# A change to a kernel

A Trainium2 kernel in raw Bass. Each change is traced through the code before it is run; then its result is given, and at the end why.

## The inputs

From the reference program:

~~~python
D_MODEL = 1024
BATCH = 1
SEQ = 512
DEPTH = 2
D_RNN = 1024
RNN_BLOCKS = 16
RNN_BLOCK = D_RNN // RNN_BLOCKS
CONV_WIDTH = 4
LRU_C = 8.0
N_HEADS = 16
QK_NOPE = 64
QK_ROPE = 32
V_HEAD = 64
Q_LORA = 384
KV_LORA = 256
ROPE_THETA = 10000.0
Q_BLOCK = 128
D_MIX = N_HEADS * V_HEAD
IN_WIDTH = 2 * D_RNN + Q_LORA + KV_LORA + QK_ROPE + 2 * D_MIX
D_FF = 3 * D_MODEL
FFN_CONV_WIDTH = 3
ALPHA = (2 * DEPTH) ** 0.25
BETA = (8 * DEPTH) ** -0.25
EPS = 1e-6
NEG_INF = -1e30
HY_WIDTH = D_MODEL // 4
HY_GROUPS = 4
ATT_WIDTH = D_MODEL // 2
ATT_HEADS = 4
ATT_HEAD_DIM = ATT_WIDTH // (2 * ATT_HEADS)
POOL_WINDOWS = (2, 4, 8, 16)
POOL_WIDTH = D_MODEL - HY_WIDTH - ATT_WIDTH
POOL_GROUP = POOL_WIDTH // len(POOL_WINDOWS)
IN_WIDTH_2 = 3 * HY_WIDTH + 3 * ATT_WIDTH + POOL_WIDTH
ROPE_THETA_2 = 500000.0
ROPE_DIM = ATT_HEAD_DIM // 4
HY_EMB = 33
HY_BANDS = (HY_EMB - 1) // 2
HY_FILTER_HIDDEN = 64
HY_DECAY_TARGET = 1e-2
HY_FAST_DECAY = 0.3
HY_SLOW_DECAY = 1.5
HY_SHIFT = 0.0
def setup_inputs(seed=0):
    out = dict(first_inputs(seed))
    for name, value in second_inputs(seed + 1).items():
        if name != "x":
            out[name + "_2"] = value
    return out
def setup_inputs(seed=0):
    import zlib
    import numpy as np
    out = dict(_drawn_inputs(seed))
    spreads = {}
    factors = {'gx_b': 8.0,
     'ga_b': 27.099,
     'q_norm_g': 8.0,
     'kv_norm_g': 8.0,
     'ffn_conv_b': 3.672,
     'hy_conv_b_2': 3.948,
     'hy_fb1_2': 6.194,
     'hy_freq1_2': 5.392,
     'hy_fb2_2': 4.656,
     'hy_freq2_2': 5.101,
     'att_lq1_2': 7.924,
     'att_lk1_2': 5.522,
     'att_lk2_2': 11.13,
     'att_subln_g_2': 3.466,
     'pool_b_2': 7.706,
     'pool_scale_2': 4.454,
     'moe_bgc_2': 7.952,
     'moe_bgf_2': 25.298,
     'ple_bg_2': 26.165,
     'att_lq2_2': 4.401}
    for name, (base, spread) in spreads.items():
        noise = np.random.default_rng([zlib.crc32(name.encode()), seed]).standard_normal(out[name].shape)
        drawn = base * np.exp(spread * noise) if base else spread * noise
        out[name] = jnp.asarray(drawn.astype(out[name].dtype))
    for name, factor in factors.items():
        out[name] = (out[name] * factor).astype(out[name].dtype)
    return out
~~~

## The kernel

This version passes the check below. Parts that the changes do not touch are left out, as marked.

~~~python
from contextlib import ExitStack
import numpy as np
import concourse.bass as bass
from concourse import mybir
F32 = mybir.dt.float32
F32R = mybir.dt.float32r
I32 = mybir.dt.int32
ALU = mybir.AluOpType
ACT = mybir.ActivationFunctionType
AXX = mybir.AxisListType.X
ds = bass.ds
P = 128
S = 512
D = 1024
# ... lines 15 to 22 left out
FC = FF // P
# ... lines 24 to 27 left out
SPLIT = 2
# ... lines 29 to 39 left out
DOWN_PER = FC // 8
# ... lines 41 to 59 left out
    at, out = 0, {}
# ... lines 61 to 67 left out
CST, NCST = columns([("ident", P), ("mask", P), ("invf", 1), ("sign", 1)])
class Count:
    def __init__(self, sem):
        self.sem, self.n, self.off = sem, 0, 0
# ... lines 72 to 74 left out
    def now(self):
        return self.off + self.n
    def step(self, eng, ins):
        self.inc(ins)
        eng.wait_ge(self.sem, self.now())
# ... lines 80 to 92 left out
    def at(self, name, kb, shape, dt=F32):
        size = int(np.prod(shape[1:])) * 4
        off = self.base + int(kb * 1024)
        assert off + size <= self.end, (name, off + size - self.end)
        return self.nc.alloc_sbuf_tensor_at(name, shape, dt, offset=off)
class Shared:
    def __init__(self, nc, mem, ps):
        self.ps = ps
# ... lines 101 to 103 left out
        self.wh = mem.at("wh", 48, [P, SPLIT, 8, P], F32R)
        self.wl = mem.at("wl", 56, [P, SPLIT, 8, P], F32R)
# ... lines 106 to 110 left out
        self.cst = mem.at("cst", 204.625, [P, NCST])
# ... lines 112 to 114 left out
def split_unit(g, nc, sem, sh, slot, split_slot, n, apart=None):
# ... lines 116 to 139 left out
        g.wait_ge(sem["unit_done"], n + 1)
# ... lines 141 to 160 left out
def three(nc, out, wh, wl, xh, xl, first, last, **kw):
    nc.tensor.matmul(out, wh, xh, start=first, stop=False, **kw)
    nc.tensor.matmul(out, wh, xl, start=False, stop=False, **kw)
    return nc.tensor.matmul(out, wl, xh, start=False, stop=last, **kw)
def unit_products(pe, nc, sem, sh, xh, xl, bank, n, parity, first=True, last=True, ready=None, order=range(8), apart=None):
    pe.wait_ge(sem["w_split"], n + 1)
    wh, wl = apart or (sh.wh[:, parity, :, :], sh.wl[:, parity, :, :])
# ... lines 168 to 170 left out
        mm = three(nc, bank, wh[:, k, :], wl[:, k, :], xh[:, k, :], xl[:, k, :],
                   first and k == order[0], last and k == order[-1])
    mm.then_inc(sem["unit_done"], 1)
def two_units(pe, nc, sem, sh, xh, xl, banks, n, parity, ready, order=tuple(range(C8)), at_first=1):
# ... lines 175 to 182 left out
                mm.then_inc(sem["unit_done"], 1)
def counts(layer, per_layer):
    def at(name, value):
        return value + layer * per_layer[name]
    return at
def shifted_norm(nc, sem, sh, r, z0, x0, t0, ident, ones_c, ones_d, eps, eps_copy, gain, shift, sqb, sqa, za, tk, of_x):
    ps, z, xh, xl = sh.ps, sh.z, sh.xh, sh.xl
# ... lines 190 to 192 left out
    delta, square, var, std, rstd, part = (tk[:, n, :] for n in range(6))
# ... lines 194 to 314 left out
    ps, z = sh.ps, sh.z
    ps_bias, ps_sums, ps_sq, ps_sq7, ps_delta = ps[:, 7, 256:256 + C8], ps[:, 1, 0:4 * C8], ps[:, 3, 0:4], ps[:, 2, 0:4], ps[:, 4, :]
    delta, square, var, std, rstd, part = (tk[:, n, :] for n in range(6))
# ... lines 318 to 381 left out
    ps, z, xh, xl = sh.ps, sh.z, sh.xh, sh.xl
# ... lines 383 to 388 left out
        V = nc.vector
# ... lines 390 to 418 left out
def first_block(nc, mem, sh, d_x, d_pos, d_cst, d_w, d_gw, d_par, d_par2):
    with ExitStack() as ctx:
        ps, xh, xl = sh.ps, sh.xh, sh.xl
        at = mem.at
# ... lines 423 to 449 left out
        tmp = at("tmp", 196, [P, 2, S])
        rope = at("rope", 200, [P, S])
        pars = [at("par_0", 202, [P, NPAR1]), at("par_1", 205.6875, [P, NPAR1])]
        cst, ones_d, eps, par2, tk, apart_next = sh.cst, sh.ones_d, sh.eps, sh.par2, sh.tk, sh.apart
# ... lines 454 to 473 left out
        sem, sem_range = sems(nc, ctx, names)
# ... lines 475 to 478 left out
        def col(layer, name, k=0):
            return one(pars[layer], k + PAR1[name][0])
        SCORE_BANK, SCORE_AT = (0, 0, 1, 2), (0, P, 0, 0)
        PB_AT = (7 * P, 8 * P, 4 * P, 0)
# ... lines 483 to 500 left out
        ident = cst[:, CST["ident"][0]:CST["ident"][0] + P]
# ... lines 502 to 510 left out
        with nc.Block() as block:
# ... lines 512 to 583 left out
            def _(pe):
                pe.sem_inc(sem["unit_done"], SPLIT)
                for layer in range(DEPTH):
# ... lines 587 to 610 left out
                    def values(c):
                        n = U_V + c
                        pe.wait_ge(sem["w_split"], at("w_split", n + 1))
                        for t in range(4):
# ... lines 615 to 619 left out
                            for k in range(KVC):
                                wh, wl = (w[:, n % 2, 4 * k:4 * k + 4, :].rearrange("p a b -> p (a b)") for w in (sh.wh, sh.wl))
                                mm = three(nc, ps[:, v_bank(t), :], lat_h[:, k, tok], lat_l[:, k, tok], wh, wl,
                                           k == 0, k == KVC - 1)
                            mm.then_inc(sem["unit_done" if t == 3 else "v_mm"], 1)
# ... lines 625 to 646 left out
                        mm.then_inc(sem["unit_done" if half else "q_mm"], 1)
# ... lines 648 to 660 left out
                            mm.then_inc(sem["unit_done"], 1)
# ... lines 662 to 685 left out
                    def weigh(p):
                        pe.wait_ge(sem["pt_ready"], at("pt_ready", 6 * p + 6))
                        for j in range(4):
                            for i in range(2):
                                h = 2 * p + i
                                mm = nc.tensor.matmul(ps[64 * i:64 * i + 64, 5, j * P:S], vals[:, j, h * VH:h * VH + VH],
                                                      pt[:, i, PT_KEYS[j]:PT_KEYS[j] + (4 - j) * P], start=(j == 0), stop=(j == 3),
                                                      skip_group_check=True)
# ... lines 694 to 776 left out
                    for m in range(C8):
                        if m >= 4:
                            pe.wait_ge(sem["z_ready"], at("z_ready", C8 + m - 3))
                        for q in range(DOWN_PER):
                            if m == 0:
                                pe.wait_ge(sem["ff_done"], at("ff_done", HEAD + FC * (q + 1) // DOWN_PER))
                            unit(ps[:, m % 4, :], U_DOWN + m * DOWN_PER + q, (m * DOWN_PER + q) % 2,
                                 hid_h[:, q * 8:q * 8 + 8, :], hid_l[:, q * 8:q * 8 + 8, :],
                                 first=q == 0, last=q == DOWN_PER - 1)
# ... lines 786 to 808 left out
                        act.wait_ge(sem["unit_done"], at("unit_done", SPLIT + u + 1))
# ... lines 810 to 834 left out
                        act.wait_ge(sem["unit_done"], at("unit_done", SPLIT + U_X + m + 1))
# ... lines 836 to 852 left out
                                act.wait_ge(sem["unit_done"], at("unit_done", SPLIT + U_V + c + 1))
# ... lines 854 to 861 left out
                        act.wait_ge(sem["unit_done"], at("unit_done", SPLIT + g_unit(m) + 1))
# ... lines 863 to 865 left out
                            act.wait_ge(sem["unit_done"], at("unit_done", SPLIT + qk_unit(h // 2) + 1))
# ... lines 867 to 905 left out
                        act.wait_ge(sem["unit_done"], at("unit_done", SPLIT + gate_unit(p, 0) + 1))
                        nc.scalar.activation(tb[:, :], ps[:, 6, :], ACT.Tanh, scale=0.5).then_inc(sem["gb_sig"], 1)
                        evac_pt(h + 1)
                        act.wait_ge(sem["unit_done"], at("unit_done", SPLIT + gate_unit(p, 1) + 1))
# ... lines 910 to 925 left out
                                act.wait_ge(sem["unit_done"], at("unit_done", SPLIT + f * 2 + (U_UP + half + 1)))
# ... lines 927 to 942 left out
            def _(dve):
# ... lines 944 to 956 left out
                ang, n, r = angles[upper, 0, :], angles[upper, 1, :], angles[upper, 2, :]
# ... lines 958 to 966 left out
                for layer in range(DEPTH):
# ... lines 968 to 1063 left out
                            dve.wait_ge(sem["unit_done"], at("unit_done", SPLIT + qk_unit(h // 2) + 1))
# ... lines 1065 to 1091 left out
                    def normalise_rows(h):
# ... lines 1093 to 1095 left out
                        for b in ORDER:
                            rows = pb[:, h % 2, PB_AT[b]:PB_AT[b] + (b + 1) * P]
# ... lines 1098 to 1143 left out
                    def do(ins):
                        step.step(dve, ins)
# ... lines 1146 to 1150 left out
                            dve.wait_ge(sem["unit_done"], at("unit_done", SPLIT + u0 + (m + 1) * per_tile))
# ... lines 1152 to 1178 left out
HW, AW, PW = D // 4, D // 2, D // 4
AHEADS = 4
HYC, AC, PC = HW // P, AW // P, PW // P
LN_EPS = 1e-5
FH = 64
FEMB = 33
EXPERTS, GROUPS, DE = 16, 4, 256
# ... lines 1186 to 1191 stand in the diff
ROWS_E = EXPERTS * P
# ... lines 1193 to 1199 left out
V_QK = V_POOL + PC
# ... lines 1201 to 1209 stand in the diff
PAR2, NPAR2 = columns([("hw", 9 * HYC), ("hb", 3 * HYC), ("fb1", 1), ("fr1", 1), ("fb2", 1), ("fr2", 1),
                       ("bias", HYC), ("lq1", 1), ("lq2", 1), ("lk1", 1), ("lk2", 1), ("lam0", 1), ("lam1", 1),
                       ("sub_g", 1), ("pool_b", PC), ("pool_s", PC), ("in_g", C8), ("in_b", C8), ("ln1_g", C8),
                       ("ln1_b", C8), ("ple_b", C8), ("rbias", 20), ("fw1", FH), ("fw2", FH), ("fw3", 2 * HW),
                       ("poolw", PC * P), ("router", C8 * 20)])
CST2, NCST2 = columns([("ident", P), ("out_g", C8), ("out_b", C8)])
RT, NRT = columns([("tri", P), ("iota", P), ("base", EXPERTS), ("over", EXPERTS), ("tile", TILES), ("tok", 8),
                   ("spare", TILES - EXPERTS), ("first", 4)])
TAB, NTAB = columns([("z", S), ("win", 4 * HW), ("trig", 2 * S), ("icnt", PC * S)])
# ... lines 1219 to 1222 left out
PER2 = {"w_split": U2, "unit_done": U2, "z_ready": C8, "x_ready": 2 * C8, "xa_ready": 2 * C8, "par_in2": 16, "tab_in": 32,
# ... lines 1224 to 1231 stand in the diff
        "picks": 1, "rank_mm": 1, "slot_mm": 1, "slots": 1, "spare_ready": 1, "idx_ready": 1, "half_ready2": 1, "xrow_mm": 8,
# ... lines 1233 to 1240 left out
def second_block(nc, mem, sh, sems_before, d_cst, d_tab, d_w, first_unit, d_par, d_p, d_pw, d_rt, d_eu, d_ed, xrows, ypicks, out):
    with ExitStack() as ctx:
        ps, z, xh, xl = sh.ps, sh.z, sh.xh, sh.xl
        at_ = mem.at
# ... lines 1245 to 1249 left out
        win = at_("win", 76, [P, 4, HW])
        hy = at_("hy", 80, [P, 3 * HYC, S])
# ... lines 1252 to 1257 left out
        icnt = at_("icnt", 132, [P, PC, S])
        emb = at_("emb", 136, [P, S])
# ... lines 1260 to 1268 stand in the diff
        spec = at_("spec", 172, [P, 8, S])
# ... lines 1270 to 1310 left out
        fold = at_("fold", 165, [P, 20])
# ... lines 1312 to 1314 left out
        hid = at_("hid", 192, [P, 2, S])
        tmp = at_("tmp2", 196, [P, 2, S])
        cst = at_("cst2", 204.625, [P, NCST2])
# ... lines 1318 to 1320 left out
        lamt = at_("lamt", 207, [P, 8])
# ... lines 1322 to 1325 left out
        za = at_("za2", 154, [P, S])
# ... lines 1327 to 1333 stand in the diff
                 "rt_in", "xrow_mm", "xrow_evac", "xrow_out", "xg_in0", "xg_in1", "xgt_mm", "xgt_lo", "xgt_hi",
# ... lines 1335 to 1337 left out
        sem, sem_range = sems(nc, ctx, names)
        def chunk(t, k):
            return t[:, k, :] if isinstance(k, int) else t[:, ds(k, 1), :]
        def col(name, k=0, n=1, rows=P):
            at_ = PAR2[name][0] + k
            return par[0:rows, at_:at_ + n]
        def con(name, k=0, n=None):
            at_, w = CST2[name]
            return cst[:, at_ + k:at_ + k + (w if n is None else n)]
        ident = con("ident")
        def turn_bank(j):
# ... lines 1349 to 1359 stand in the diff
        LAST_FIRST = (6, 7, 0, 1, 2, 3, 4, 5)
        entry = entry_norm(nc, sem, sh, sh.cst[:, 0:P], par, PAR2["in_g"][0], PAR2["in_b"][0], tk1)
        norms = [shifted_norm(nc, sem, sh, layer, (1 + layer) * C8, (1 + 2 * layer) * C8, layer * C8, ident, ones_c[:, :], ones_d[:, :],
                              eps[:, 0:1], eps[:, 2:3], lambda k: col("ln1_g", k), lambda k: col("ln1_b", k),
                              sqb, sqa[:, :], za[:, :], tk1, False) for layer in range(DEPTH)]
        nc.all_engine_barrier(sems_to_clear=range(min(sem_range.start, sems_before.start), max(sem_range.stop, sems_before.stop)))
        with nc.Block() as block:
            @block.sync
            def _(sp):
                for layer in range(DEPTH):
# ... lines 1370 to 1375 left out
                    sp.dma_start(icnt[:, :, :], d_tab[:, a:a + w].rearrange("p (a n) -> p a n", a=PC)).then_inc(sem["tab_in"], 16)
                    def load_up(j):
                        b, row = j % EW_BUFS, layer * ROWS_E + j * P
                        sp.dma_start(ew[:, b, 0:EW_UP], d_eu[row:row + P, :]).then_inc(sem[f"ew_up{b}"], 16)
                    def load_down(j):
                        b, row = j % EW_BUFS, layer * ROWS_E + j * P
# ... lines 1382 to 1389 left out
                    sp.wait_ge(sem["s_mm2"], at("s_mm2", 4 * AHEADS))
                    load_ple(early_p[:, :, :], early_w[:, :, :].rearrange("p a b -> p (a b)"), 0)
                    stream_units(sp, sem, sh.ring, d_w, first_unit, layer * U2 + V_OUT + 2, layer * U2 + V_PLEG)
                    sp.wait_ge(sem["unit_done"], at("unit_done", SPLIT + V_PLEG))
# ... lines 1394 to 1418 left out
                    for c in range(4):
                        for q in range(2):
                            row = (4 * q + c) * P
                            sp.dma_start(yg[:, 2 * c + q, :], ypicks[row:row + P, :]).then_inc(sem[f"yg_in{c}"], 16)
# ... lines 1423 to 1428 left out
            def _(g):
# ... lines 1430 to 1434 left out
                for layer in range(DEPTH):
                    at = counts(layer, PER2)
# ... lines 1437 to 1459 stand in the diff
                    split_apart(g, nc, sem, sh, u0 + V_OUT + SPLIT, apart_out)
                    split = u0 + V_OUT + 1 + SPLIT
                    for m in range(C8 - 1):
                        upto = u0 + V_OUT + m + 1 + SPLIT
# ... lines 1464 to 1526 left out
            def _(pe):
                pe.sem_inc(sem["unit_done"], SPLIT)
                for layer in range(DEPTH):
                    at = counts(layer, PER2)
                    T = nc.tensor
                    def unit(bank, n, parity, rh=xh, rl=xl, **kw):
                        unit_products(pe, nc, sem, sh, rh, rl, bank, at("w_split", n), parity, **kw)
                    def flat(w, n, half):
                        return w[:, n % 2, half * 4:half * 4 + 4, :].rearrange("p a b -> p (a b)")
                    if layer == 0:
                        entry[0](pe)
                    two_units(pe, nc, sem, sh, xh, xl, (ps[:, 6, :], ps[:, 7, :]), at("w_split", V_POOL), 0, at("x_ready", 0),
                              **({"order": LAST_FIRST, "at_first": 2} if layer else {}))
# ... lines 1540 to 1546 stand in the diff
                            pe.wait_ge(sem["cos_done"], at("cos_done", n - 3))
                        unit(ps[:, n % 4, :], V_QK + n, n % 2, apart=apart if n == 0 else None)
                        if n == 0:
                            pe.wait_ge(sem["par_in2"], at("par_in2", 16))
                            pe.wait_ge(sem["tab_in"], at("tab_in", 32))
                            pe.wait_ge(sem["pool_in"], at("pool_in", PC))
                            T.matmul(ps[0:FH, 6, :], col("fw1", 0, FH, FEMB), emb[0:FEMB, :],
                                     start=True, stop=True).then_inc(sem["f_mm"], 1)
                            pe.wait_ge(sem["lam_prod"], at("lam_prod", 1))
                            pe.wait_ge(sem["consts"], 2)
                            pe.wait_ge(sem["cst_in2"], 16)
                            T.matmul(ps[:, 7, 0:2], ones[:, :], lamt[:, 0:2], start=True, stop=True).then_inc(sem["lam_mm"], 1)
                        if n == 3:
                            pe.wait_ge(sem["sine"], at("sine", 1))
                            pe.wait_ge(sem["lam_exp"], at("lam_exp", 1))
# ... lines 1562 to 1568 left out
                    for q in range(AC):
# ... lines 1570 to 1579 left out
                        mm.then_inc(sem["unit_done"], 1)
                    def hyena_unit(j):
# ... lines 1582 to 1587 left out
                        if j >= HY_EARLY:
                            pe.wait_ge(sem["spec_evac"], at("spec_evac", 2 * NF - 5 + j))
                        unit(ps[:, 6 + j % 2, :], hy_unit(j), hy_unit(j) % 2)
                    def values_out():
# ... lines 1592 to 1626 stand in the diff
                        if n >= 2:
                            pe.wait_ge(sem["p_ready2"], at("p_ready2", 2 * (n - 1)))
# ... lines 1629 to 1636 left out
                        mm.then_inc(sem["s_mm2"], 1)
                    def turn(n):
# ... lines 1639 to 1641 left out
                        else:
                            pe.wait_ge(sem["pool_done"], at("pool_done", PC))
# ... lines 1644 to 1675 left out
                        pe.wait_ge(sem["pool_y"], at("pool_y", n + 1))
                        T.matmul(ps[:, 4 + n, :], col("poolw", n * P, P), pacc[:, n, 0:S], start=True, stop=True
                                 ).then_inc(sem["poolm_mm"], 1)
# ... lines 1679 to 1706 left out
                                mm.then_inc(sem["unit_done"], 1)
# ... lines 1708 to 1711 left out
                    pe.wait_ge(sem["hy_done"], at("hy_done", 1))
                    out_pair((0,))
                    turn_out(AHEADS - 1)
                    pe.wait_ge(sem["hy_done"], at("hy_done", 2))
# ... lines 1716 to 1798 left out
                    def expert_up(j):
# ... lines 1800 to 1802 left out
                        for u in range(UP_PARTS):
# ... lines 1804 to 1807 left out
                            for i in range(2):
                                k, part = 2 * u + i, slice(i * S, i * S + S)
# ... lines 1810 to 1859 left out
            def _(act):
                for layer in range(DEPTH):
# ... lines 1862 to 1872 left out
                        act.wait_ge(sem["unit_done"], at("unit_done", SPLIT + hy_unit(j) + 1))
# ... lines 1874 to 1880 left out
                        act.wait_ge(sem["unit_done"], at("unit_done", SPLIT + V_POOL + n + 1))
                        A(pool[:, n, PADW:PADW + S], ps[:, 6 + n, :], ACT.Copy).then_inc(sem["pool_in"], 1)
                    for n in range(2 * AC):
                        act.wait_ge(sem["unit_done"], at("unit_done", SPLIT + V_QK + n + 1))
                        A(qk[:, n, :], ps[:, n % 4, :], ACT.Copy, scale=0.125 if n < AC else 1.0).then_inc(sem["proj_evac2"], 1)
                        if n == 1:
                            act.wait_ge(sem["lam_mm"], at("lam_mm", 1))
                            A(lamt[:, 2:4], ps[:, 7, 0:2], ACT.Exp).then_inc(sem["lam_exp"], 1)
# ... lines 1889 to 1892 left out
                    def stack_high(h):
# ... lines 1894 to 1897 left out
                        if h == 3:
                            act.wait_ge(sem["st_lo"], at("st_lo", 3))
                            act.wait_ge(sem["s_mm2"], at("s_mm2", 4))
# ... lines 1901 to 1905 left out
                        A(kb[64:P, :], qk[64:P, AC + h, :], ACT.Copy).then_inc(sem["st_hi"], 1)
# ... lines 1907 to 1909 left out
                    act.wait_ge(sem["unit_done"], at("unit_done", SPLIT + V_V + AC))
                    for t in range(4):
# ... lines 1912 to 1923 stand in the diff
                          ).then_inc(sem["vt_hi"], 1)
# ... lines 1925 to 1932 left out
                    def evac_at(n):
# ... lines 1934 to 1936 left out
                        A(att[:, n % 2, :], ps[:, 4, :], ACT.Copy).then_inc(sem["at_ready"], 1)
                    def head_out(n):
# ... lines 1939 to 1943 left out
                        A(osb[:, h % 2, b, :], ps[:, 5, 0:P], ACT.Copy, scale=r).then_inc(sem["o_sc"], 1)
# ... lines 1945 to 1950 left out
                        if n == 3:
                            act.wait_ge(sem["norm_raw"], at("norm_raw", 1))
                            A(lamt[:, 6:8], lamt[:, 6:8], ACT.Sqrt, bias=eps[:, 1:2]).then_inc(sem["norm_std"], 1)
                    hy_tile(0)
                    act.wait_ge(sem["norm_mm"], at("norm_mm", 1))
                    A(lamt[:, 6:8], ps[:, 7, 0:2], ACT.Copy).then_inc(sem["norm_raw"], 1)
# ... lines 1957 to 1959 left out
                    for n in range(4 * AHEADS):
                        evac_at(n)
                        if n + 2 < 4 * AHEADS:
# ... lines 1963 to 1965 left out
                        if n == VT_AT:
# ... lines 1967 to 1978 stand in the diff
                    for m in range(C8):
# ... lines 1980 to 1982 left out
                        if m == 2:
                            act.wait_ge(sem["p_in"], at("p_in", 32))
                            A(early_ph[:, :, :], early_p[:, :, :], ACT.Copy, scale=0.5).then_inc(sem["pt_hi"], 1)
                            A(early_wh[:, :, :], early_w[:, :, :], ACT.Copy).then_inc(sem["pt_hi"], 1)
                    def ple_evac(m):
                        act.wait_ge(sem["pq_mm"], at("pq_mm", m + 1))
                        A(spec[:, m, :], ps[:, PLE_BANK[m], :], ACT.Copy).then_inc(sem["pq_evac"], 1)
# ... lines 1990 to 1995 left out
                    A(pT_h[:, :, :], pT[:, :, :], ACT.Copy, scale=0.5).then_inc(sem["pt_hi"], 1)
                    A(late_wh[:, :, :], late_w[:, :, :], ACT.Copy).then_inc(sem["pt_hi"], 1)
# ... lines 1998 to 2006 left out
                        act.wait_ge(sem["unit_done"], at("unit_done", SPLIT + V_PLEG + m + 1))
# ... lines 2008 to 2069 left out
                    for i, k in enumerate(LAST_FIRST):
                        if i % 4 == 0:
                            act.wait_ge(sem["xt_mm"], at("xt_mm", 7 + i // 4))
                        if layer + 1 < DEPTH:
                            g_, b_ = col("in_g", k), col("in_b", k)
                            A(xh[:, k, :], ps[:, k, :], ACT.Identity, scale=g_, bias=b_)
                        else:
                            g_, b_ = con("out_g", k, 1), con("out_b", k, 1)
# ... lines 2078 to 2080 left out
            def _(dve):
                step = Count(sem["dve_step2"])
                dve.sem_inc(sem["z_ready"], C8)
                for layer in range(DEPTH):
                    at = counts(layer, PER2)
                    V = nc.vector
                    def do(ins):
                        step.step(dve, ins)
# ... lines 2089 to 2116 left out
                    def pooling(n):
# ... lines 2118 to 2120 left out
                        for half in range(2):
# ... lines 2122 to 2127 left out
                            rows = slice(64 * half, 64 * half + 64)
                            do(V.tensor_tensor(pacc[rows, n, 0:S], cur[rows, lo:lo + S], icnt[rows, n, :], ALU.mult))
                        V.tensor_tensor(pacc[:, n, 0:S], pacc[:, n, 0:S], src[:, PADW:PADW + S], ALU.subtract
                                        ).then_inc(sem["pool_y"], 1)
# ... lines 2132 to 2159 left out
                            dve.wait_ge(sem["lam_exp"], at("lam_exp", 1))
# ... lines 2161 to 2172 left out
                            dve.wait_ge(sem["s_mm2"], at("s_mm2", 4))
# ... lines 2174 to 2184 left out
                    for w, op in ((0, ALU.add), (2, ALU.subtract)):
                        cols = slice(w * HW, w * HW + HW)
# ... lines 2187 to 2189 left out
                    def values_low(c):
                        dve.wait_ge(sem["vt_hi"], at("vt_hi", c + 1))
                        cols = slice(HW + c * P, HW + c * P + P)
                        V.tensor_tensor(rhs3_l[:, :, cols], ps[:, 6 + c, :].rearrange("p (t e) -> p t e", e=P), rhs3_h[:, :, cols],
                                        ALU.subtract).then_inc(sem["vt_ready"], 1)
                    def pool_out(n):
                        dve.wait_ge(sem["poolm_mm"], at("poolm_mm", n + 1))
                        do(V.tensor_scalar(tmp[:, n, :], ps[:, 4 + n, :], col("pool_b", n), col("pool_s", n), ALU.add, ALU.mult))
                        split(tmp[:, n, :], mix_h[:, HYC + AC + n, :], mix_l[:, HYC + AC + n, :], "pool_done")
                    def row_max(n):
                        dve.wait_ge(sem["s_mm2"], at("s_mm2", n + 1))
                        V.reduce_max(small[:, n % 2, 2:4], ps[:, 2 * (n % 2):2 * (n % 2) + 2, :], AXX, negate=True
                                     ).then_inc(sem["nmax2"], 1)
                    def difference(n):
                        dve.wait_ge(sem["p_ready2"], at("p_ready2", 2 * n + 2))
                        sm, r = small[:, n % 2, :], recips(n)
                        do(V.reciprocal(r, sm[:, 4:6]))
# ... lines 2207 to 2212 stand in the diff
                        V.tensor_tensor(osb[:, h % 2, :, :], osb[:, h % 2, :, :],
                                        headv[:, h % 2, 4:8].unsqueeze(2).to_broadcast([P, 4, P]), ALU.mult
                                        ).then_inc(sem["o_nrm"], 1)
                    def att_out(h):
                        dve.wait_ge(sem["ot_mm"], at("ot_mm", h + 1))
                        V.tensor_scalar(tmp[:, h % 2, :], ps[:, 4, :], lamt[:, 5:6], None, ALU.mult).then_inc(sem["ot_taken"], 1)
                        dve.wait_ge(sem["ot_taken"], at("ot_taken", h + 1))
                        split(tmp[:, h % 2, :], mix_h[:, HYC + h, :], mix_l[:, HYC + h, :], "att_done")
                    def hyena_out():
                        dve.wait_ge(sem["att_done"], at("att_done", AHEADS - 1))
# ... lines 2223 to 2229 stand in the diff
                    stack_low(2)
# ... lines 2231 to 2233 left out
                    for n in range(PC):
# ... lines 2235 to 2238 left out
                    for n in range(4 * AHEADS):
# ... lines 2240 to 2251 left out
                        if n == VT_AT:
                            values_low(0)
                            values_low(1)
                        if n == 5:
                            dve.wait_ge(sem["norm_std"], at("norm_std", 1))
# ... lines 2257 to 2262 stand in the diff
                    att_out(AHEADS - 1)
                    do(V.memset(router[:, :, 20:32], 0.0))
                    do(V.tensor_tensor(fold[:, :], ident[:, 0:20], ident[:, 32:52], ALU.add))
                    for g in (64, 96):
                        do(V.tensor_tensor(fold[:, :], fold[:, :], ident[:, g:g + 20], ALU.add))
                    V.tensor_copy(router[:, :, 0:20], col("router", 0, C8 * 20).rearrange("p (k n) -> p k n", n=20)
                                  ).then_inc(sem["router_ready"], 1)
                    norm = norms[layer][1]
                    for m in range(C8):
                        if m == 4:
# ... lines 2273 to 2276 left out
                            V.tensor_tensor(early_wl[:, :, :], early_w[:, :, :], early_wh[:, :, :], ALU.subtract).then_inc(sem["pt_lo"], 1)
                        norm.before(dve, do, m)
                        dve.wait_ge(sem["unit_done"], at("unit_done", SPLIT + V_OUT + m + 1))
                        norm.add(dve, do, m, ps[:, (m + 2) % 4, :])
                    norm.normalise(dve, do)
                    V.tensor_scalar(half_b[:, :], col("ple_b", 0, C8), 0.5, None, ALU.mult).then_inc(sem["half_ready2"], 1)
# ... lines 2283 to 2302 left out
                        do(V.tensor_tensor(oh, oh, con_rt("first").unsqueeze(1).to_broadcast([P, 4, 4]), ALU.mult))
# ... lines 2304 to 2381 left out
                    for q in range(2):
                        part = slice(4 * q, 4 * q + 4)
# ... lines 2384 to 2487 left out
        ps = ctx.enter_context(nc.psum_tensor("ps", [P, 8, S], F32))
        mem = Memory(nc)
        sh = Shared(nc, mem, ps)
# ... lines 2491 to 2506 left out
def _first_layout(a):
    out = {}
    w1, gw, par = [], [], []
    for l in range(DEPTH):
# ... lines 2511 to 2539 left out
        up = _units(a["w_up"][l]).reshape(2, FC, P, 1024).transpose(1, 0, 2, 3).reshape(2 * FC, P, 1024)
        w1 += [up, _units(a["w_down"][l])]
        par.append(np.concatenate([_cols(a[n][l]) for n in (
            "conv_w", "conv_b", "gx_b", "ga_b", "lru_lambda", "q_norm_g", "kv_norm_g", "ln1_g", "ln1_b", "ln2_g",
            "ln2_b", "ffn_conv_w", "ffn_conv_b")], 1))
# ... lines 2545 to 2549 left out
    cst = np.zeros((P, NCST), np.float32)
    cst[:, :P] = np.eye(P)
    cst[:, P:2 * P] = np.where(np.arange(P)[None, :] > np.arange(P)[:, None], -1e30, 0.0)
    half = ROPE // 2
# ... lines 2554 to 2557 left out
def _rows(v, rows=P):
    v = np.asarray(v, np.float32)
    v = v.reshape(v.shape[0], -1)
    return np.concatenate([v, np.zeros((P - v.shape[0], v.shape[1]), np.float32)], 0)
def _wide_units(w):
# ... lines 2563 to 2574 stand in the diff
    cos, sin = np.ones((P, S)), np.zeros((P, S))
    inv = (500000.0 ** (-np.arange(0, rd, 2) / rd)).astype(np.float32)
    a = (t.astype(np.float32)[None, :] * inv[:, None]).astype(np.float64)
    for c in (0, 64):
        for i in range(rd // 2):
            for r, sign in ((c + i, -1.0), (c + i + rd // 2, 1.0)):
                cos[r], sin[r] = np.cos(a[i]), sign * np.sin(a[i])
    cst["trig"] = np.concatenate([cos, sin], 1)
    tt = np.linspace(0.0, 1.0, S, dtype=np.float32)
    wp = (np.float32(2 * np.pi) * t.astype(np.float32) / np.float32(S)).astype(np.float32)
    bands = np.linspace(1e-4, (FEMB - 1) // 2 - 1, (FEMB - 1) // 2, dtype=np.float32)
    za = (wp[:, None] * bands[None, :]).astype(np.float64)
# ... lines 2587 to 2593 stand in the diff
        icnt[64 * (g % 2):64 * (g % 2) + 64, g // 2] = 1.0 / (hi - lo + 1)
    cst["icnt"] = icnt.reshape(P, PC * S)
    return dft, idft, cst
def _second_layout(a):
    out = {}
    dft, idft, cst = _tables()
# ... lines 2600 to 2603 left out
    for l in range(DEPTH):
# ... lines 2605 to 2614 left out
        up = np.concatenate([a["moe_w1_2"][l], a["moe_w3_2"][l]], -1).reshape(EXPERTS, C8, P, 2 * DE).transpose(0, 2, 1, 3)
        down = a["moe_w2_2"][l].reshape(EXPERTS, EC, P, D).transpose(0, 2, 1, 3)
# ... lines 2617 to 2643 left out
        par.append(np.concatenate([parts[n] for n in PAR2], 1))
# ... lines 2645 to 2656 left out
def _layout(inputs):
    a = {k: np.asarray(v) for k, v in inputs.items()}
    first, second = _first_layout(a), _second_layout(a)
# ... lines 2660 to 2674 left out
~~~

## The check

Each version is built for the chip and then run in the instruction-level simulator with its race detector on. The run must end, and the outputs must be finite and agree with the reference within bounds. A version can fail by a data race, a semaphore race, a deadlock, NaN or inf, wrong values, a read of memory that it has not written, or a refusal by the build. The simulator fills memory that was never written with NaN and refuses most reads of bytes that still belong to an earlier tile.

## Change 1, to the kernel above

~~~diff
--- before.py
+++ after.py
@@ -1186,6 +1186,7 @@
 EC = DE // P
 PLE = 256
 NF = S // P
+NG = NF // 2
 TILES = EXPERTS + 7
 EW_UP, EW_DOWN = C8 * 2 * DE, EC * D
 EW_BUFS = 3
@@ -1201,9 +1202,9 @@
 V_V = V_QK + 2 * AC
 V_HYA = V_V + AC
 V_DFT = V_HYA + HY_EARLY
-V_HYB = V_DFT + NF
+V_HYB = V_DFT + NG
 V_IDFT = V_HYB + 3 * HYC - HY_EARLY
-V_OUT = V_IDFT + NF
+V_OUT = V_IDFT + NG
 V_PLEG = V_OUT + C8
 U2 = V_PLEG + C8
 PLE_EARLY = 4
@@ -1224,8 +1225,8 @@
         "trig_in": 32, "p_in": 64, "pq_mm": C8, "pq_evac": PLE_EARLY, "rt_in": 16, "proj_evac2": 2 * AC, "cos_done": 2 * AC, "ot_taken": AHEADS, "hy_tap": 3 * HYC, "hy_ready": 3 * HYC, "hy_v": HYC,
         "f_mm": 2, "angle": 2, "sine": 2, "filt_mm": 4, "kf_win": 4, "kf_done": 2, "sqk": 1,
         "norm_mm": 1, "norm_raw": 1, "norm_std": 1, "qk_ready": 2 * AC, "st_hi": AHEADS, "st_lo": AHEADS, "v_ready2": 4, "pool_in": PC, "pool_zero": 1,
-        "pool_y": PC, "poolm_mm": PC, "pool_done": PC, "vt_mm": HYC, "vt_hi": HYC, "vt_ready": HYC, "dft_mm": NF,
-        "spec_evac": 2 * NF, "ys_ready": 2, "hy_done": HYC, "lam_prod": 1, "lam_mm": 1, "lam_exp": 1, "s_mm2": 4 * AHEADS,
+        "pool_y": PC, "poolm_mm": PC, "pool_done": PC, "vt_mm": HYC, "vt_hi": HYC, "vt_ready": HYC, "dft_mm": 3 * NG, "even_out": NF,
+        "spec_evac": 2 * NF, "ys_ready": NG, "hy_done": HYC, "lam_prod": 1, "lam_mm": 1, "lam_exp": 1, "s_mm2": 4 * AHEADS,
         "nmax2": 4 * AHEADS, "p_ready2": 8 * AHEADS, "a_ready2": 4 * AHEADS, "t_mm2": 4 * AHEADS, "at_ready": 4 * AHEADS,
         "o_mm2": 4 * AHEADS, "o_sc": 4 * AHEADS, "o_sq": 4 * AHEADS, "o_std": AHEADS, "o_nrm": AHEADS, "ot_mm": AHEADS,
         "att_done": AHEADS, "router_ready": 1, "logit_mm": 1, "logits": 1, "route_mm": 1, "r_max": 2, "r_exp": 2,
@@ -1260,9 +1261,9 @@
         rhs3_h = at_("rhs3_h", 148, [P, 4, 3 * HW], F32R)
         rhs3_l = at_("rhs3_l", 160, [P, 4, 3 * HW], F32R)
         ys_h = at_("ys_h", 148, [P, 2 * NF, HW], F32R)
-        ytmp = at_("ytmp", 156, [P, NF, HW])
+        folded = at_("folded", 156, [P, NF, HW])
         ys_l = at_("ys_l", 160, [P, 2 * NF, HW], F32R)
-        yfull = at_("yfull", 168, [P, NF, HW])
+        yfull = [at_("yfull0", 188, [P, 2, 2, HW]), at_("yfull1", 168, [P, 2, 2, HW])]
         pool = at_("pool", 172, [P, PC, S + 2 * PADW])
         pacc = at_("pacc", 176.25, [P, PC, S + 2 * PADW])
         pw = at_("pw", 180.5, [P, 2, S + 2 * PADW])
@@ -1327,7 +1328,7 @@
         names = (STREAM_SEMS + LN_SEMS + SHIFT_SEMS + ["par_in2", "cst_in2", "tab_in", "trig_in", "p_in", "proj_evac2", "cos_done", "ot_taken", "hy_tap",
                  "hy_ready", "hy_v", "f_mm", "angle", "sine", "filt_mm", "kf_win", "kf_done",
                  "sqk", "norm_mm", "norm_raw", "norm_std", "qk_ready", "st_hi", "st_lo", "v_ready2", "pool_in", "pool_zero", "pool_step", "pool_y",
-                 "poolm_mm", "pool_done", "vt_mm", "vt_hi", "vt_ready", "dft_mm", "spec_evac", "ys_ready",
+                 "poolm_mm", "pool_done", "vt_mm", "vt_hi", "vt_ready", "dft_mm", "even_out", "spec_evac", "ys_ready",
                  "hy_done", "lam_prod", "lam_mm", "lam_exp", "s_mm2", "nmax2", "p_ready2", "a_ready2",
                  "t_mm2", "at_ready", "o_mm2", "o_sc", "o_sq", "o_std", "o_nrm", "ot_mm", "att_done", "dve_step2",
                  "router_ready", "logit_mm", "logits", "route_mm", "r_max", "r_exp", "picks", "rank_mm", "slot_mm", "slots", "spare_ready", "idx_ready", "half_ready2",
@@ -1349,11 +1350,14 @@
             return 0 if j else 4
         def hy_unit(j):
             return V_HYA + j if j < HY_EARLY else V_HYB + j - HY_EARLY
+        def tokens(t):
+            first = t // 2 + 2 * P * (t % 2)
+            return slice(first, first + 2 * P - 1, 2)
         def recips(n):
             at_ = 8 + n % 4 * 2
             return headv[:, n // 4 % 2, at_:at_ + 2]
         HY_AT = {0: 2, 1: 3, 7: 4, 8: 5}
-        DFT_AT, VT_AT, IDFT_AT = (3, 4, 5, 6), 2, (12, 13, 13, 14)
+        DFT_AT, VT_AT, IDFT_AT = (3, 4, 5, 6), 2, (12, 13)
         ROWS_AT, RANK_AT, LIST_AT = {2: (1, 2), 3: (3, 4), 4: (5, 6), 5: (7,)}, 3, 6
         NEXT_AT = (10, 12)
         PLE_BANK, PLE_FILL = (3, 2, 7, 3), {0: (0,), 1: (1,), 2: range(2, 2 * PLE_EARLY)}
@@ -1437,23 +1441,36 @@
                     nc.gpsimd.memset(pool[:, :, :], 0.0).then_inc(sem["pool_zero"], 1)
                     if layer == 0:
                         entry[3](g)
-                    def spectra_product():
+                    def spectra_product(q):
                         G = nc.gpsimd
-                        g.wait_ge(sem["spec_evac"], at("spec_evac", 2 * NF))
-                        kr, vr = spec[:, 0:NF, 0:HW], spec[:, 0:NF, HW:2 * HW]
-                        vs, ks = spec[:, NF:2 * NF, 0:HW], spec[:, NF:2 * NF, HW:2 * HW]
-                        y = yfull[:, :, :]
+                        g.wait_ge(sem["spec_evac"], at("spec_evac", NF * (q + 1)))
+                        kr, vr = spec[:, NF * q:NF * q + 2, 0:HW], spec[:, NF * q:NF * q + 2, HW:2 * HW]
+                        vs, ks = spec[:, NF * q + 2:NF * q + 4, 0:HW], spec[:, NF * q + 2:NF * q + 4, HW:2 * HW]
+                        part_product = hid[:, 1, :].rearrange("p (a b) -> p a b", b=HW)
                         for part, (a, b, op) in enumerate(((kr, ks, ALU.subtract), (ks, kr, ALU.add))):
-                            rows = slice(part * NF, part * NF + NF)
+                            y = yfull[q][:, part, :, :]
                             step.step(g, G.tensor_tensor(y, vr, a, ALU.mult))
-                            step.step(g, G.tensor_tensor(ytmp[:, :, :], vs, b, ALU.mult))
-                            step.step(g, G.tensor_tensor(y, y, ytmp[:, :, :], op))
-                            step.step(g, G.tensor_scalar(ys_h[:, rows, :], y, 1.0, 0.0, ALU.mult, ALU.add))
-                            G.tensor_tensor(ys_l[:, rows, :], y, ys_h[:, rows, :], ALU.subtract).then_inc(sem["ys_ready"], 1)
-                            g.wait_ge(sem["ys_ready"], at("ys_ready", part + 1))
+                            step.step(g, G.tensor_tensor(part_product, vs, b, ALU.mult))
+                            step.step(g, G.tensor_tensor(y, y, part_product, op))
+                    def fold(q):
+                        G = nc.gpsimd
+                        for part in range(2):
+                            up, down = yfull[q][:, part, 0, :], yfull[q][:, part, 1, :]
+                            for parity in range(2):
+                                G.tensor_tensor(folded[:, 2 * part + parity, :], up, down, ALU.subtract if part != parity else ALU.add
+                                                ).then_inc(step.sem, 1)
+                                step.n += 1
+                        g.wait_ge(step.sem, step.now())
+                        rows = slice(q, 2 * NF, 2)
+                        step.step(g, G.tensor_scalar(ys_h[:, rows, :], folded[:, :, :], 1.0, 0.0, ALU.mult, ALU.add))
+                        G.tensor_tensor(ys_l[:, rows, :], folded[:, :, :], ys_h[:, rows, :], ALU.subtract).then_inc(sem["ys_ready"], 1)
+                        g.wait_ge(sem["ys_ready"], at("ys_ready", q + 1))
                     u0 = layer * U2
                     split_units(g, nc, sem, sh, u0 + SPLIT + 1, u0 + V_IDFT)
-                    spectra_product()
+                    for q in range(NG):
+                        spectra_product(q)
+                    for q in range(NG):
+                        fold(q)
                     split = u0 + V_IDFT
                     norm = norms[layer][3]
                     split_units(g, nc, sem, sh, split, u0 + V_OUT + SPLIT)
@@ -1540,7 +1557,7 @@
                     def filters(t):
                         if t >= 2:
                             pe.wait_ge(sem["kf_win"], at("kf_win", t - 1))
-                        T.matmul(ps[:, 6 + t % 2, :], hid[0:FH, 1, t * P:t * P + P], col("fw3", 0, 2 * HW, FH),
+                        T.matmul(ps[:, 6 + t % 2, :], hid[0:FH, 1, tokens(t)], col("fw3", 0, 2 * HW, FH),
                                  start=True, stop=True).then_inc(sem["filt_mm"], 1)
                     for n in range(2 * AC):
                         if n >= 4:
@@ -1592,35 +1609,37 @@
                         pe.wait_ge(sem["hy_v"], at("hy_v", HYC))
                         for c in range(HYC):
                             for t in range(4):
-                                mm = T.transpose(ps[:, 6 + c, t * P:t * P + P], hy[:, 4 + c, t * P:t * P + P], ident)
+                                mm = T.transpose(ps[:, 6 + c, t * P:t * P + P], hy[:, 4 + c, tokens(t)], ident)
                             mm.then_inc(sem["vt_mm"], 1)
                     def spectra(n):
-                        u = V_DFT + n // 2
+                        q, part, parity = n // 4, n // 2 % 2, n % 2
+                        u = V_DFT + q
                         if n == 0:
                             pe.wait_ge(sem["kf_done"], at("kf_done", 2))
                             pe.wait_ge(sem["vt_ready"], at("vt_ready", HYC))
-                        if n % 2 == 0:
+                        if n % 4 == 0:
                             pe.wait_ge(sem["w_split"], at("w_split", u + 1))
                         if n >= 2:
-                            pe.wait_ge(sem["spec_evac"], at("spec_evac", n - 1))
-                        cols = slice(0, 2 * HW) if n < NF else slice(HW, 3 * HW)
-                        for t in range(4):
-                            b_ = (n % 2) * 4 + t
-                            mm = three(nc, ps[:, 6 + n % 2, :], sh.wh[:, u % 2, b_, :], sh.wl[:, u % 2, b_, :],
-                                       rhs3_h[:, t, cols], rhs3_l[:, t, cols], t == 0, t == 3)
-                        mm.then_inc(sem["dft_mm" if n % 2 == 0 else "unit_done"], 1)
+                            pe.wait_ge(sem["spec_evac"], at("spec_evac", n // 2 * 2))
+                        cols = slice(HW, 3 * HW) if part else slice(0, 2 * HW)
+                        for half in range(2):
+                            b_, t = 4 * part + 2 * parity + half, 2 * parity + half
+                            mm = three(nc, ps[:, 6 + parity, :], sh.wh[:, u % 2, b_, :], sh.wl[:, u % 2, b_, :],
+                                       rhs3_h[:, t, cols], rhs3_l[:, t, cols], half == 0, half == 1)
+                        mm.then_inc(sem["unit_done" if n % 4 == 3 else "dft_mm"], 1)
                     def inverse(q):
                         n = V_IDFT + q
                         if q == 0:
-                            pe.wait_ge(sem["ys_ready"], at("ys_ready", 2))
+                            pe.wait_ge(sem["ys_ready"], at("ys_ready", NG))
                             pe.wait_ge(sem["hy_ready"], at("hy_ready", 3 * HYC))
                         pe.wait_ge(sem["w_split"], at("w_split", n + 1))
-                        for kk in range(2):
-                            f = 2 * q + kk
+                        for i in range(NF):
+                            row = i // 2 * NF + 2 * q + i % 2
+                            wh, wl = (w[:, n % 2, 2 * i:2 * i + 2, :].rearrange("p a b -> p (a b)") for w in (sh.wh, sh.wl))
                             for c in range(HYC):
                                 ch = slice(c * P, c * P + P)
-                                mm = three(nc, ps[:, 6 + c, :], ys_h[:, f, ch], ys_l[:, f, ch], flat(sh.wh, n, kk),
-                                           flat(sh.wl, n, kk), f == 0, f == 7, skip_group_check=True)
+                                mm = three(nc, ps[:, 6 + c, q * 2 * P:(q + 1) * 2 * P], ys_h[:, row, ch], ys_l[:, row, ch], wh, wl,
+                                           i == 0, i == NF - 1, skip_group_check=True)
                         mm.then_inc(sem["unit_done"], 1)
                     def scores(n):
                         h, b = n // 4, n % 4
@@ -1912,12 +1931,9 @@
                         A(v4[:, t, :], ps[:, t, :], ACT.Copy).then_inc(sem["v_ready2"], 1)
                     act.wait_ge(sem["kf_done"], at("kf_done", 2))
                     A(filt[:, :, :, :], filt[:, :, :, :], ACT.Square).then_inc(sem["sqk"], 1)
-                    def spectra_out(n):
-                        if n % 2:
-                            act.wait_ge(sem["unit_done"], at("unit_done", SPLIT + V_DFT + n // 2 + 1))
-                        else:
-                            act.wait_ge(sem["dft_mm"], at("dft_mm", n // 2 + 1))
-                        A(spec[:, n, :], ps[:, 6 + n % 2, :], ACT.Copy).then_inc(sem["spec_evac"], 1)
+                    def even_out(m):
+                        act.wait_ge(sem["dft_mm"], at("dft_mm", m // 2 * 3 + m % 2 * 2 + 1))
+                        A(spec[:, 2 * m + 1, :], ps[:, 6, :], ACT.Copy).then_inc(sem["even_out"], 1)
                     def values_high(c):
                         act.wait_ge(sem["vt_mm"], at("vt_mm", c + 1))
                         A(rhs3_h[:, :, HW + c * P:HW + c * P + P], ps[:, 6 + c, :].rearrange("p (t e) -> p t e", e=P), ACT.Copy
@@ -1967,12 +1983,10 @@
                             values_high(0)
                             values_high(1)
                         if n in DFT_AT:
-                            spectra_out(2 * (n - DFT_AT[0]))
+                            even_out(n - DFT_AT[0])
                         head_out(n)
                         if n == 2:
                             stack_high(3)
-                        if n in DFT_AT:
-                            spectra_out(2 * (n - DFT_AT[0]) + 1)
                     norm = norms[layer][2]
                     norm.residual(act, 0)
                     norm.root_there(act)
@@ -2207,6 +2221,19 @@
                         do(V.tensor_scalar(sm[:, 8:9], r[:, 1:2], sm[:, 4:5], lamt[:, 4:5], ALU.mult, ALU.mult))
                         V.scalar_tensor_tensor(pexp[:, n % 2, 0, :], pexp[:, n % 2, 1, :], sm[:, 8:9], pexp[:, n % 2, 0, :],
                                                ALU.mult, ALU.add).then_inc(sem["a_ready2"], 1)
+                    def spectra_out(m):
+                        q, part = m // 2, m % 2
+                        if part:
+                            dve.wait_ge(sem["unit_done"], at("unit_done", SPLIT + V_DFT + q + 1))
+                        else:
+                            dve.wait_ge(sem["dft_mm"], at("dft_mm", 3 * q + 2))
+                        dve.wait_ge(sem["even_out"], at("even_out", m + 1))
+                        even, odd = spec[:, 2 * m + 1, :], ps[:, 7, :]
+                        V.tensor_tensor(spec[:, 2 * m, :], even, odd, ALU.add).then_inc(sem["spec_evac"], 1)
+                        dve.wait_ge(sem["spec_evac"], at("spec_evac", 2 * m + 1))
+                        if part:
+                            even, odd = odd, even
+                        V.tensor_tensor(spec[:, 2 * m + 1, :], even, odd, ALU.subtract).then_inc(sem["spec_evac"], 1)
                     def norm_out(h):
                         dve.wait_ge(sem["o_std"], at("o_std", h + 1))
                         do(V.reciprocal(headv[:, h % 2, 4:8], headv[:, h % 2, 4:8]))
@@ -2223,7 +2250,9 @@
                         dve.wait_ge(sem["unit_done"], at("unit_done", SPLIT + V_OUT))
                         for c in range(HYC):
                             do(V.tensor_scalar(tmp[:, c, :], hy[:, 4 + c, :], col("bias", c), None, ALU.mult))
-                            do(V.scalar_tensor_tensor(tmp[:, c, :], ps[:, 6 + c, :], lamt[:, 6 + c:7 + c], tmp[:, c, :], ALU.mult, ALU.add))
+                            natural = tmp[:, c, :].rearrange("p (t o) -> p t o", o=2)
+                            do(V.scalar_tensor_tensor(natural, ps[:, 6 + c, :].rearrange("p (o t) -> p t o", o=2), lamt[:, 6 + c:7 + c], natural,
+                                                      ALU.mult, ALU.add))
                             do(V.tensor_tensor(tmp[:, c, :], tmp[:, c, :], hy[:, c, :], ALU.mult))
                             split(tmp[:, c, :], mix_h[:, c, :], mix_l[:, c, :], "hy_done")
                         dve.wait_ge(sem["hy_done"], at("hy_done", HYC))
@@ -2257,6 +2286,8 @@
                             do(V.reciprocal(lamt[:, 6:8], lamt[:, 6:8]))
                         if n >= 6 and n % 4 == 2:
                             att_out((n - 6) // 4)
+                        if n in DFT_AT:
+                            spectra_out(n - DFT_AT[0])
                         if n == IDFT_AT[-1]:
                             hyena_out()
                     norm_out(AHEADS - 1)
@@ -2563,12 +2594,11 @@
     return w.reshape(-1, 2, P, S).transpose(0, 2, 1, 3).reshape(-1, P, 2 * S)
 def _tables():
     t = np.arange(S)
-    f = np.arange(S) + 0.5
+    f = np.arange(S // 2) + 0.5
     ang = 2 * np.pi * np.outer(t, f) / (2 * S)
-    fwd = np.concatenate([np.cos(ang), np.sin(ang)], 1)
-    b = fwd.reshape(4, P, 2 * NF, P).transpose(2, 1, 0, 3)
-    dft = b.reshape(NF, 2, P, 4 * P).transpose(0, 2, 1, 3).reshape(NF, P, 8 * P)
-    idft = _wide_units(np.concatenate([np.cos(ang).T, np.sin(ang).T], 0) / S)
+    both = np.stack([np.cos(ang), np.sin(ang)]).reshape(2, 2, P, 2, NG, P)
+    dft = both.transpose(4, 2, 0, 3, 1, 5).reshape(NG, P, 8 * P)
+    idft = both.reshape(2, 2 * P, 2, NG, P).transpose(2, 4, 0, 3, 1).reshape(NG, P, 8 * P) * 2 / S
     cst = {}
     cst["ident"] = np.eye(P)
     rd = 64 // 4
@@ -2587,7 +2617,7 @@
     cst["z"] = _rows(np.concatenate([tt[:, None], np.cos(za), -np.sin(za)], 1).T)
     deltas = np.linspace(np.log(1e-2) / 1.5, np.log(1e-2) / 0.3, HW)
     win = np.exp(-tt.astype(np.float64)[:, None] * np.abs(deltas)[None, :])
-    cst["win"] = win.reshape(4, P, HW).transpose(1, 0, 2).reshape(P, 4 * HW)
+    cst["win"] = win.reshape(2, P, 2, HW).transpose(2, 0, 1, 3).reshape(4, P, HW).transpose(1, 0, 2).reshape(P, 4 * HW)
     icnt = np.zeros((P, PC, S))
     for g, w in enumerate((2, 4, 8, 16)):
         lo, hi = np.clip(t - w // 2, 0, S - 1), np.clip(t + w // 2 - 1, 0, S - 1)
~~~

### Trace

1. Hunks in order.
- `NG = NF // 2` = 2. `V_HYB`, `V_OUT` and later unit numbers fall by 2 and then 4.
- `PER2`: `dft_mm` 6, new `even_out` 4, `ys_ready` 2.
- Buffers: `ytmp` becomes `folded` (156 KiB). `yfull` becomes two 4 KiB buffers, at 188 and 168.
- `even_out` joins the semaphore names.
- `tokens(t)` is added, and `IDFT_AT` goes from (12, 13, 13, 14) to (12, 13).
- GpSimd: product per q, then `fold(q)`.
- PE: `filters`, `values_out`, `spectra` (banks 6/7) and `inverse` are rewritten.
- ACT: `even_out(m)` replaces `spectra_out`.
- DVE: new `spectra_out(m)`; `hyena_out` reads PSUM through an (o t) view.
- Loop: `spectra_out` is placed before the `hyena_out` test.
- Tables: half the frequencies, `* 2 / S`, `win` in parity order.

2. Token order. `tokens(t)` starts at t//2 + 256*(t%2): 0, 256, 1, 257, with step 2 and 128 entries. Slot t = 2*parity + half then holds token 256*half + 2*p + parity. The table reshape (2, 2, P, 2, NG, P) of `both` reads part, half, p, parity, block, f: 2*2*128*2*2*128 = 262144 = 2*512*256. Transpose (4,2,0,3,1,5) gives block 4*part + 2*parity + half, which is `b_`. `win` is reshaped (half, p, parity) and transposed to (parity, half, p), so it agrees too.

3. `dft_mm` counts. Only n = 3 and 7 increment `unit_done`, so n = 0,1,2,4,5,6 bring `dft_mm` to 1..6. `even_out(m)` waits for m//2*3 + m%2*2 + 1 = 1, 3, 4, 6, which are n = 0, 2, 4, 6. `spectra_out` waits for 2 and 5 (n = 1, 5), or for `unit_done` at V_DFT+q+1 (n = 3, 7). Every count meets its producer. `spec_evac` reaches 8 and `even_out` reaches 4, as in `PER2`.

4. Can PE overwrite bank 6 or 7 too soon? Spectra 2 waits for `spec_evac` 2, spectra 4 for 4 and spectra 6 for 6. The DVE gives these after its own `even_out` wait and after both of its reads of bank 7. ACT reads bank 6 and DVE bank 7, which are different banks. Each DVE op has one PSUM input, as the Trainium skill's PSUM page requires. The late Hyena units wait for 2*NF - 5 + j. If `HY_EARLY` is 4 (its line is left out), j = 4 waits for 7, by which time `even_out(3)` has read bank 6, and j = 5 waits for 8. Those uses are ordered.

5. DVE writes the sum to `spec[:, 2*m, :]`, then waits for `spec_evac` 2m+1 before overwriting 2m+1, so the first op has finished reading that operand. The mirrored frequency 512-g gives cos factor (-1)^t and sin factor -(-1)^t. That calls for even-odd on cosines and odd-even on sines, and the swap under `if part` does exactly this.

6. Do the new GpSimd buffers hit live data? Product 0 starts at `spec_evac` 4, while `rhs3_h` and `rhs3_l` (148 to 172) are still being read. It writes only 188..192 and `hid[:, 1, :]` (194..196). Product 1 writes 168..172 only after `spec_evac` 8, when all DFT products are complete. `fold` follows both products. What else may occupy 188 is in left-out lines, so nothing is concluded there. `hid[:, 1, :]` was last seen in `filters`, which finished long before. Each GpSimd result is waited for before use: the four folds increment `step.sem`, then `g.wait_ge(step.sem, step.now())`. The local name `fold` shadows the tensor only inside GpSimd's function, and the printed tensor uses are in DVE's.

7. Inverse layout. `fold(q)` puts `folded[2*part+parity]` in row q + 4*part + 2*parity. `inverse` reads i//2*4 + 2*q + i%2 with q as parity and i%2 as frequency block, which agrees. Its unit has 4 pieces of 256 columns, and the output fills columns 0..255 for q = 0 and 256..511 for q = 1. The two `start` matmuls in one bank belong to groups that follow each other. Clearing written-bits at q = 1 leaves the finished data of q = 0 intact, since the PSUM page says bits are cleared and not data. The `(o t) -> p t o` view then restores natural order.

8. Is the scale right? Take K and V both 1 at token 0. Every Yc is 1 and every Ys is 0. Formerly 512 terms over S gave 1. Now `folded` is 2 for the cosines, and 256 terms times 2 times 2/512 give 2. The printed `* 2 / S` doubles the long convolution relative to `/ S`, and no printed hunk halves anything. This would be a wrong value if the run reached an output.

9. The moved call: `if n == IDFT_AT[-1]: hyena_out()` formerly fired at n = 14 and now fires at n = 13. Does anything in `hyena_out` depend on n = 14? It begins `dve.wait_ge(sem["att_done"], at("att_done", AHEADS - 1))`, which is 3 in layer 0. `att_done` is signalled by the `split(..., "att_done")` in `att_out(h)`, which DVE issues itself, four times per layer against `"att_done": AHEADS`. The same helper gives one `hy_done` per call (`PER2` has HYC, with two calls), so each call is one increment.

10. Run the DVE loop. `if n >= 6 and n % 4 == 2: att_out((n - 6) // 4)` calls `att_out(0)` at n = 6, `att_out(1)` at n = 10 and `att_out(2)` at n = 14. `att_out(3)` comes after the loop. At n = 13, 13 % 4 = 1, so none is called and `att_done` is at most 2. DVE then waits for 3. The third increment stands behind that wait in DVE's own program order. Before the change, n = 14 ran `att_out(2)` first and `hyena_out` second, so the wait was met.

11. Could another source supply the third increment? The full set of `att_out` calls is 0, 1, 2 from this formula plus `att_out(AHEADS - 1)`, which already fills the count of 4 per layer. The left-out lines of the loop have no remaining head to call. The stop is therefore closed within one engine, with no dependence on timing.

12. Consequence: DVE stops in layer 0 of the second block at n = 13. The other engines later run out of row maxima, differences and `hy_done`, for example PE at `pe.wait_ge(sem["hy_done"], at("hy_done", 1))`.

13. Ranking. The self-wait on `att_done` holds on every schedule and is met before the doubled inverse scale can reach an output. The unseen occupant of 188 is only an open point. The forecast is a deadlock, with the scale as a second fault hidden behind it.

Verdict before the run: it deadlocks (chance of passing: 3 in 100).

### Result

The version deadlocked.

~~~text
DeadlockException: Deadlock detected!
simulate(): machine quiescent with 5 timeline(s) still parked — deadlock:
  Core 0: DVE waits for an instruction of its own.
  The program has branches, so an instruction said to be still to come may never run.
  Core 0: DVE is stuck at I-21009 (EventSemaphore, just before kernel.py:2252): att_done (Sem171) is 2 and must be >= 3. DVE I-21040 (TensorTensor, kernel.py:2105) would add 1, but comes 17 instructions after this wait, on the same engine; 5 more instructions would add to it.
  Core 0: PL is stuck at I-12278 (EventSemaphore, just before kernel.py:119): unit_done (Sem203) is 26 and must be >= 28. PE I-14263 (Matmult, kernel.py:164) would add 1, but comes 60 instructions after I-14195, where PE is stuck; 55 more instructions would add to it.
  Core 0: PE is stuck at I-14195 (EventSemaphore, just before kernel.py:1666): a_ready2 (Sem180) is 15 and must be >= 16. DVE I-21034 (TensorScalarPtr, kernel.py:2222) would add 1, but comes 14 instructions after I-21009, where DVE is stuck; 16 more instructions would add to it.
  Core 0: SP is stuck at I-11783 (DMACopy, kernel.py:114): w_split (Sem202) is 27 and must be >= 28. PL I-12281 (TensorTensor, kernel.py:121) would add 1, but comes 2 instructions after I-12278, where PL is stuck; 40 more instructions would add to it.
  Core 0: ACT is stuck at I-19144 (EventSemaphore, just before kernel.py:1953): t_mm2 (Sem179) is 15 and must be >= 16. PE I-14199 (Matmult, kernel.py:1666) would add 1, but comes 4 instructions after I-14195, where PE is stuck; 16 more instructions would add to it.
~~~

## Trying a fix

Steps 9 to 11 found the stop: DVE is held at `att_done` 2 of 3 because `IDFT_AT[-1]` is now 13, ahead of `att_out(2)`. A repair must put `hyena_out` after n = 14 work. Step 8 found the doubled `* 2 / S` behind it, which is mended too.

~~~diff
--- before.py
+++ after.py
@@ -2289,5 +2289,5 @@
                         if n in DFT_AT:
                             spectra_out(n - DFT_AT[0])
-                        if n == IDFT_AT[-1]:
+                        if n == IDFT_AT[-1] + 1:
                             hyena_out()
                     norm_out(AHEADS - 1)
@@ -2599,5 +2599,5 @@
     both = np.stack([np.cos(ang), np.sin(ang)]).reshape(2, 2, P, 2, NG, P)
     dft = both.transpose(4, 2, 0, 3, 1, 5).reshape(NG, P, 8 * P)
-    idft = both.reshape(2, 2 * P, 2, NG, P).transpose(2, 4, 0, 3, 1).reshape(NG, P, 8 * P) * 2 / S
+    idft = both.reshape(2, 2 * P, 2, NG, P).transpose(2, 4, 0, 3, 1).reshape(NG, P, 8 * P) / S
     cst = {}
     cst["ident"] = np.eye(P)
~~~

At n = 14 the loop runs `att_out(2)` and then `hyena_out`, as before the change, so `att_done` 3 precedes its wait. PE keeps its two inverse units at 12 and 13. With folded pairs, 256 terms of 2 over S give 1, the former scale. No count or buffer changes. The remaining risk is a later reader of the moved buffers at 188 and 194 in left-out lines, or a value slip; both look small. Chance of passing: 86 in 100.

The patched version passed the check.

The run confirms that `att_out(2)` before `hyena_out` at n = 14 ends the stop; the patched version was not run on a chip. This cures the fault and gives up only the call at n = 13. "A repair must put `hyena_out` after n = 14 work" is too strong: a wait for 2 at n = 13 would also be met, though no run tried it and left-out lines may need the third count. No run tested `/ S` alone; the passing outputs agree with it, but that `* 2 / S` was wrong rests on arithmetic. "PE keeps its two inverse units at 12 and 13" guessed at left-out lines. Of "the moved buffers at 188 and 194", only `yfull0` moved; `hid` stays at 192.

## Why change 1 failed

The deciding rule, from the code and confirmed by the message, is that an engine cannot pass a wait whose missing increment follows it in its own stream. Before the change the tuple's last entry, 14, was also the trip of `att_out(2)`, which stands above the call, so the third increment was issued before the wait. A chip would hang too: the Trainium skill's page on debugging hangs names unsatisfiable semaphore waits as a cause.

The trace in hindsight. Steps 9 to 11 decided it. The count of 4 per layer closes the left-out part of the loop, and the message agrees: one increment plus 5 more are 6, two left in layer 0 and four in layer 1.

Step 12 is false in "for example PE at `pe.wait_ge(sem["hy_done"], at("hy_done", 1))`": PE stopped at `a_ready2`. Its "row maxima" is not borne out either, as no engine is parked on `nmax2`.

Step 8 recounts correctly: 2 × 256 × 2 / 512 = 2. The patched version has `/ S`; the doubled scale was never run through to an output, so no run shows that fault by itself. The doubt in step 6 about the occupant of 188 rested on left-out lines; the patched version ran to its end without a simulator complaint there.

To carry over. When a change moves a call within an engine's stream, rerun that engine's loop up to the new place. For each wait in the moved call on a semaphore that only this engine raises, count the increments it has already issued; where another engine raises it, check that this engine can do so without anything that follows the call.
